# A change to a kernel

A Trainium2 kernel in raw Bass. Each change is traced through the code before it is run; then its result is given, and at the end why.

## The inputs

From the reference program:

~~~python
D_MODEL = 1024
BATCH = 1
SEQ = 512
DEPTH = 2
HEAD_DIM = 64
ROPE_DIM = HEAD_DIM // 4
ROPE_THETA = 500000.0
NORM_EPS = 1e-6
Q_BLOCK = 128
D_FF = 4 * D_MODEL
A_HEADS = 8
A_NOPE = HEAD_DIM - ROPE_DIM
A_KV_RANK = 256
IDX_HEADS = 8
IDX_DIM = 64
TOPK_MAX = 256
B_HEADS = 8
C_HEADS = 16
C_KV_GROUPS = 2
C_HPG = C_HEADS // C_KV_GROUPS
CMP_LEN = 32
CMP_STRIDE = 16
CMP_HIDDEN = 2 * HEAD_DIM
SEL_LEN = 64
SEL_N_MAX = 16
WINDOW = 512
N_BRANCH = 3
FORCE_SCORE = 1e4
AB_WIDTHS = (A_HEADS * HEAD_DIM, A_KV_RANK, ROPE_DIM, IDX_HEADS * IDX_DIM, IDX_DIM, IDX_HEADS,
             B_HEADS * HEAD_DIM, B_HEADS * HEAD_DIM, B_HEADS * HEAD_DIM, B_HEADS)
AB_IN = sum(AB_WIDTHS)
C_WIDTHS = (C_HEADS * HEAD_DIM,) + (C_KV_GROUPS * HEAD_DIM,) * 6 + (C_HEADS * N_BRANCH,)
C_IN = sum(C_WIDTHS)
MIX_WIDTH_AB = (A_HEADS + B_HEADS) * HEAD_DIM
MIX_WIDTH_C = C_HEADS * HEAD_DIM
N_EVEN = (DEPTH + 1) // 2
N_ODD = DEPTH // 2
DEPTH_2 = 1
CHUNK = 64
DA_HEADS = 4
DA_HEAD_DIM = 64
def setup_inputs(seed=0):
    out = dict(first_inputs(seed))
    for name, value in second_inputs(seed + 1).items():
        if name != "x":
            out[name + "_2"] = value
    return out
def setup_inputs(seed=0):
    import zlib
    import numpy as np
    out = dict(_drawn_inputs(seed))
    spreads = {}
    factors = {'a_kv_norm': 5.487,
     'a_kidx_norm': 2.954,
     'c_pe_k': 25.96,
     'c_pe_v': 5.017,
     'qn_g_2': 8.0,
     'kn_g_2': 5.425,
     'lam_q1_2': 5.761,
     'lam_k1_2': 5.164,
     'lam_q2_2': 10.753,
     'lam_k2_2': 2.804,
     'subln_g_2': 15.058,
     'sb_out_g_2': 13.511,
     'b_router_g_2': 21.704,
     'b_router_e_2': 23.264,
     'g_ffn_2': 5.74}
    for name, (base, spread) in spreads.items():
        noise = np.random.default_rng([zlib.crc32(name.encode()), seed]).standard_normal(out[name].shape)
        drawn = base * np.exp(spread * noise) if base else spread * noise
        out[name] = __import__('jax').numpy.asarray(drawn.astype(out[name].dtype))
    for name, factor in factors.items():
        out[name] = (out[name] * factor).astype(out[name].dtype)
    return out
~~~

## The kernel

This version passes the check below. Parts that the changes do not touch are left out, as marked.

~~~python
from contextlib import ExitStack
import numpy as np
import concourse.bass as bass
from concourse import mybir
from concourse.alu_op_type import AluOpType as ALU
F32 = mybir.dt.float32
I32 = mybir.dt.int32
U32 = mybir.dt.uint32
ACT = mybir.ActivationFunctionType
AX = mybir.AxisListType
P = 128
T = 512
# ... lines 13 to 15 left out
NB = T // P
D_FF = 4096
FT = D_FF // P
# ... lines 19 to 27 left out
NE, NG, EPG = 32, 4, 8
# ... lines 29 to 39 left out
N_AB, N_C, N_2, N_O = 24, 16, 24, 8
CH_AB = 0
CH_ABO = CH_AB + N_AB
# ... lines 43 to 46 left out
CH_2 = CH_M1 + 2 * FT
CH_2O = CH_2 + N_2
N_CH = CH_2O + N_O
SINGLE = ((CH_AB + 18) // 2, (CH_C + 6) // 2)
FORGET, INDEX = slice(96, 104), slice(104, 112)
MLP = [("up", 0), ("up", 1), ("down", 0), ("up", 2), ("down", 1), ("up", 3), ("down", 2), ("down", 3)]
SCALED = {"ab": 0, "m0": N_AB, "c": N_AB + FT, "m1": N_AB + FT + N_C, "2": N_AB + 2 * FT + N_C, "end": N_AB + 2 * FT + N_C + N_2}
PAIRS = {"ab": 0, "abo": 4, "m0": 8, "h0": 12, "c": 28, "co": 32, "m1": 36, "h1": 40, "2": 56, "2o": 60}
def shape_constants():
# ... lines 56 to 58 left out
    c["ident"] = np.eye(P)
# ... lines 60 to 117 left out
        self.at, w = {}, 0
# ... lines 119 to 135 left out
def lay_out(i):
# ... lines 137 to 151 left out
    def ml(l):
        up, down = chunks(i["mlp_w1"][l]), chunks(i["mlp_w2"][l]).reshape(KT, FT // KT, P, -1)
        return [up[KT * q:KT * (q + 1)] if kind == "up" else down[:, q] for kind, q in MLP]
# ... lines 155 to 210 left out
        self.bank, self.filled, self.emptied = bank, filled, emptied
        self.n, self.at = 0, {}
# ... lines 213 to 215 left out
        self.at[name] = self.n
class Core:
# ... lines 218 to 227 left out
    def sb(self, name, shape, dt=F32, stack=None):
        self.names += 1
        return (stack or self.stack).enter_context(self.nc.sbuf_tensor(f"{name}_{self.names}", shape, dt)).ap()
    def const(self, name):
        return self.cpack.view(self.consts, name)
    def vec(self, name):
        return self.vpack.view(self.vecs, name)
def signals(k):
    s = k.s
    s.new("x_in0", "x_in1", "x_in2", "x_in3", "vecs_in", "consts_in", "tables_in", *(f"ring_in{j}" for j in range(RING)))
    s.new("gains_in", "eps_ready", "u_ready", "h_ready", "prod_done", "first_out", "shared", "combined", "ws_ready", "us_ready", "scaled")
# ... lines 239 to 242 left out
    s.new("idx_done", "idx_read", "idx_added")
    s.new("lg_done", "masked", "exp_done", "t_done", "turned0", "turned1")
    s.new("c_lg_done", "c_masked", "c_exp_done", "c_scaled", "c_t_done", "c_turned0", "c_turned1", "c_weighed")
# ... lines 246 to 248 left out
    s.new("d_lg_done", "d_masked", "d_exp_done", "d_mixed", "d_t_done", "d_turned0", "d_turned1")
    s.new("z_done", "z_read", "z_read_w", "z_least", "z_log", "sp_ready", "later_done", "z_less", "a_ready", "o_normed")
def buffers(k):
# ... lines 252 to 263 left out
    k.bank = [k.stack.enter_context(nc.psum_tensor(f"bank{b}", [P, T], F32)).ap() for b in range(8)]
    k.ch6 = Channel(k.bank[6], k.s["filled6"], k.s["emptied6"])
    k.ch7 = Channel(k.bank[7], k.s["filled7"], k.s["emptied7"])
# ... lines 267 to 274 left out
    with ExitStack() as st:
        soft_buffers(k, st)
        k.y = sb("y_ab", [P, N_AB + 1, T], stack=st)
# ... lines 278 to 284 left out
        k.add = k.y[:, BV + 2:BV + 5, :]
# ... lines 286 to 320 left out
    with ExitStack() as st:
        soft_buffers(k, st)
        k.y2 = sb("y_2", [P, N_2, T], stack=st)
# ... lines 324 to 335 left out
    k.hscr = nc.dram_tensor("h_tokens", [2 * T, D // 2], F32, kind="Internal").ap()
    k.yscr = nc.dram_tensor("y_pairs", [4 * T, D // 2], F32, kind="Internal").ap()
    k.scr = nc.dram_tensor("bias_scratch", [4, P * LV], F32, kind="Internal").ap()
# ... lines 339 to 346 left out
    k.ET = [k.et[:, b, :] for b in range(2)]
    k.on2 = k.sb("o_tokens", [P, 2, T], stack=st)
    k.on = [k.on2[:, b, :].rearrange("p (b d) -> p b d", d=P) for b in range(2)]
def program(nc, t, cpack, vpack, out):
    with ExitStack() as stack:
        k = Core(nc, t, cpack, vpack, out, stack)
        signals(k)
        buffers(k)
        k.act_own, k.dve_own = Chain(k.s["act_chain"]), Chain(k.s["dve_chain"])
        tensor_program(k)
        scalar_program(k)
        vector_program(k)
        sync_program(k)
        moe_buffers(k)
        moe(k)
AQ, AQI, BQ, BK, CKV, MI, BV = 0, 4, 8, 12, 16, 18, 20
KC, VC, KS, KW, VS, VW, GL, SPARE, CQ = 0, 1, 2, 3, 4, 5, 6, 7, 8
DQ, DK, DV, SQ, SK, SV = 0, 4, 8, 12, 16, 20
ROPED = {n: i + 1 for i, n in enumerate(
    ["mi"] + [("aqi", m) for m in range(4)] + [("aq", m) for m in range(4)] + ["kc", "ks", "kw"] + [("cq", m) for m in range(8)])}
FOX = [("fox", m, b) for m in range(4) for b in range(NB)]
DSA = [("dsa", m, b) for m in range(4) for b in range(NB)]
SOFT = FOX + DSA
NSA = [(m, x, b) for m in range(8) for x in range(2) for b in range(NB)]
DA = [(h, b) for h in range(4) for b in range(NB)]
def logits_bank(k, n, a):
    return k.bank[2 * (n % 2) + a]
def causal(k, b):
    return k.const("causal")[:, T - P * (b + 1):T]
def tensor_program(k):
    pe, s = k.pe, k.s
    pe_project(k, CH_AB, N_AB, "ab", lambda: pe_sums(k, "norm_a0", 1))
    pe_ab_prepare(k)
    pe_index(k)
    pe_soft(k)
    pe_out(k, CH_ABO, "abo", (2, 3, 0, 1))
    pe_mlp(k, CH_M0, 0, lambda: pe_sums(k, "norm_m0", 2))
    pe_project(k, CH_C, N_C, "c", lambda: pe_sums(k, "norm_a1", 3))
    pe_nsa(k)
    pe_out(k, CH_CO, "co")
    pe_mlp(k, CH_M1, 1, lambda: pe_sums(k, "norm_m1", 4))
    pe_project(k, CH_2, N_2, "2", lambda: pe_fin_sums(k))
    pe_2_prepare(k)
# ... lines 390 to 395 stand in the diff
    for i in range(count):
        n = len(k.square_free)
        pe.wait_ge(s["square_ready"], n + 1)
        ins = pe.matmul(ch.bank, k.const(weights), k.sqp[n % 2], start=i == 0, stop=i == count - 1)
        if i < count - 1:
            ins.then_inc(s["square_used"], 1)
            k.square_used += 1
            k.square_free.append((s["square_used"], k.square_used))
    ch.end(ins, name)
    k.square_free.append((ch.filled, ch.n))
def pe_sums(k, name, n):
    pe, s, ch = k.pe, k.s, k.ch7
    pe.wait_ge(s["consts_in"], 16)
    pe.wait_ge(s["sums_ready"], 7 * n)
    pe.wait_ge(ch.emptied, ch.n)
    ch.end(pe.matmul(ch.bank, k.const("ones"), k.sums, start=True, stop=True), name)
def pe_fin_sums(k):
    pe, s, ch = k.pe, k.s, k.ch6
    pe_sums(k, "norm_fin", 5)
    pe.wait_ge(s["sums_ready_g"], 7)
    pe.wait_ge(ch.emptied, ch.n)
    ch.end(pe.matmul(ch.bank, k.const("ones"), k.sumg, start=True, stop=True), "norm_a2")
OPENING = [c // 2 for c in (CH_AB, CH_ABO, CH_M0, CH_C, CH_CO, CH_M1, CH_2, CH_2O)]
def block_parts(k, n):
    at = {1: 0, 6: 2, 7: 4, 5: 6, 2: 1, 4: 3, 3: 5} if n in OPENING else {1: 0, 6: 1, 7: 2, 5: 3, 2: 4, 4: 5, 3: 6}
    return {p: k.bank[4 * (n % 2) + h // 2][:, h % 2 * HT:(h % 2 + 1) * HT] for p, h in at.items()}
def pairs_before(n):
    return n - sum(m < n for m in SINGLE)
def halves(w):
    v = w.rearrange("p (k two) m -> p two k m", two=2)
    return v[:, 0, :, :], v[:, 1, :, :]
def pe_block(k, c, tile, sums, at=None, order=(0, 1, 2, 3), mid=None, among=None):
    pe, s, n = k.pe, k.s, c // 2
    if n in SINGLE:
        pe_single(k, c, tile, sums)
        return
    part = block_parts(k, n)
    a11, a12 = halves(k.ring[c % RING])
    a21, a22 = halves(k.ring[(c + 1) % RING])
    s1, s2, s4 = k.ws[n % 2]
    t1, t2, t4 = sums
    if n >= 2:
        pe.wait_ge(s["combined"], 2 * (n - 1))
    if n % 2:
        for ch in k.channels:
# ... lines 441 to 457 left out
        for at, (bank, w, x) in enumerate(four):
# ... lines 459 to 483 left out
def pe_single(k, c, tile, sums):
# ... lines 485 to 487 left out
    pe.wait_ge(s["combined"], 2 * (n - 1))
    if n % 2:
        for ch in k.channels:
            pe.wait_ge(ch.emptied, ch.n)
    pe.wait_ge(s[f"ring_in{c % RING}"], 16 * (c // RING + 1))
    pe.wait_ge(s[f"ring_in{(c + 1) % RING}"], 16 * ((c + 1) // RING + 1))
    for j in range(4):
        ins = pe.matmul(left, even[:, j, :], tile(2 * j)[:, 0:HT], start=j == 0, stop=j == 3)
    ins.then_inc(s["prod_done"], 1)
    for j in range(4):
        ins = pe.matmul(top, odd[:, j, :], tile(2 * j + 1)[:, 0:HT], start=j == 0, stop=j == 3)
    ins.then_inc(s["prod_done"], 1)
    for j in range(4):
        ins = pe.matmul(bottom, even[:, j, :], sums[0][:, j, :], start=j == 0, stop=False)
    ins.then_inc(s["prod_done"], 1)
    for j in range(4):
        pe.matmul(bottom, odd[:, j, :], tile(2 * j + 1)[:, HT:T], start=False, stop=j == 3).then_inc(s["prod_done"], 1)
def pe_project(k, first, n, name, mid):
    for j in range(0, n, 2):
        pe_block(k, first + j, lambda kk: k.u[:, kk, :], k.us[name], None if j else PAIRS[name], mid=None if j else mid,
                 among=(lambda part: pe_c_among(k, j // 2, part)) if name == "c" and j in (4, 8, 12) else None)
def pe_out(k, first, name, order=(0, 1, 2, 3)):
    for j in range(0, N_O, 2):
        pe_block(k, first + j, lambda kk: k.u[:, kk, :], k.us[name], None if j else PAIRS[name], order)
def pe_mlp(k, first, layer, mid):
    pe, s = k.pe, k.s
    for i, (kind, q) in enumerate(MLP):
        for j in range(0, KT, 2):
            c = first + KT * i + j
            if kind == "up":
                start = i == 0 and j == 0
                pe_block(k, c, lambda kk: k.um[:, kk, :], k.us[f"m{layer}"], PAIRS[f"m{layer}"] if start else None, mid=mid if start else None)
            else:
                if j == 0:
                    pe.wait_ge(s["us_ready"], 4 * (PAIRS[f"h{layer}"] + 4 * (q + 1)))
                pe_block(k, c, lambda kk: k.hs[q % 2][:, kk, :], k.us["h"][q % 2])
def pe_rope(k, ch, name, src):
    pe = k.pe
    pe.wait_ge(ch.emptied, ch.n)
    ch.end(pe.matmul(ch.bank, k.const("swap"), src, start=True, stop=True), ("rope", name))
def pe_turn(k, ch, name, tiles):
    pe = k.pe
    pe.wait_ge(ch.emptied, ch.n)
    for m, src in enumerate(tiles):
        ins = pe.transpose(ch.bank[:, m * P:(m + 1) * P], src, k.const("ident"))
    ch.end(ins, name)
def pe_ab_prepare(k):
# ... lines 535 to 540 stand in the diff
    pe_turn(k, k.ch6, "w_idx", [y[:, MI, b * P:(b + 1) * P] for b in range(NB)])
    for b in range(NB):
        pe_turn(k, k.channels[(b + 1) % 2], ("v_fox", b), [y[:, BV + m, b * P:(b + 1) * P] for m in range(4)])
    pe.wait_ge(s["ki_normed"], 1)
    pe_rope(k, k.ch7, "mi", mi)
    pe.wait_ge(s["roped"], ROPED["mi"])
    pe.wait_ge(k.ch7.emptied, k.ch7.n)
    k.ch7.end(pe.matmul(k.ch7.bank, k.const("dup"), mi, start=True, stop=True), "ki")
    pe_rope(k, k.ch6, ("aqi", 0), y[:, AQI, :])
    pe.wait_ge(s["wu_in"], 80)
    pe.wait_ge(s["ck_ready"], 2)
def pe_k_dsa(k, m):
    pe, y, ch = k.pe, k.y, k.ch7
    pe.wait_ge(ch.emptied, ch.n)
    for r in range(2):
        pe.matmul(ch.bank, k.wuk[r][m // 2][:, m % 2 * P:(m % 2 + 1) * P], y[:, CKV + r, :], start=r == 0, stop=False)
    ch.end(pe.matmul(ch.bank, k.const("sel_rope"), y[:, MI, :], start=False, stop=True), ("k_dsa", m))
def pe_v_dsa(k, b):
    pe, y, ch = k.pe, k.y, k.ch7
    pe.wait_ge(ch.emptied, ch.n)
    for r in range(2):
        ins = pe.matmul(ch.bank, y[:, CKV + r, b * P:(b + 1) * P], k.wuv[:, r, :], start=r == 0, stop=r == 1)
    ch.end(ins, ("v_dsa", b))
def pe_index(k):
    pe, s = k.pe, k.s
    pe.wait_ge(k.ch7.emptied, k.ch7.at["ki"])
    ki = k.kd[:, 3, :]
    n = 0
    for m in range(4):
        if m in (1, 2):
# ... lines 571 to 576 stand in the diff
            for a in range(2):
                r = slice(a * HD, (a + 1) * HD)
                if n >= 4:
                    pe.wait_ge(s["idx_read"], n - 3)
                pe.matmul(k.bank[2 + n % 4][:, 0:P * (b + 1)], q[r, b * P:(b + 1) * P], ki[r, 0:P * (b + 1)],
                          start=True, stop=True).then_inc(s["idx_done"], 1)
# ... lines 583 to 594 stand in the diff
            pe_rope(k, k.ch7, ("aq", m), k.y[:, AQ + m, :])
        if m in (1, 2) and at == 0:
            pe_k_dsa(k, m + 1)
        if m < 4 and at == 2:
            pe_v_dsa(k, m)
        if 0 <= step - 2 < len(SOFT):
            pe_soft_turn(k, step - 2)
        if 0 <= step - 3 < len(SOFT):
            pe_soft_values(k, step - 3)
        if m < 4 and at == 3:
            pe_row(k, m, 0)
        if 0 <= step - 4 < len(SOFT) and SOFT[step - 4][2] == NB - 1:
            pe_store(k, step - 4)
def pe_row(k, h, q):
    pe, s, ch = k.pe, k.s, k.ch7
    w = T if q == 0 else LV - T
    pe.wait_ge(s["tables_in"], 16)
    pe.wait_ge(s["vecs_in"], 16)
    pe.wait_ge(ch.emptied, ch.n)
    ch.end(pe.matmul(ch.bank[:, 0:w], k.vec("rel")[0:BUCKETS, h * P:(h + 1) * P],
                     k.const("buckets")[0:BUCKETS, q * T:q * T + w], start=True, stop=True), ("row", h, q))
def pe_soft_logits(k, n):
    pe, s = k.pe, k.s
    kind, m, b = SOFT[n]
    if n >= 2:
        pe.wait_ge(s["masked"], 2 * (n - 1))
    if kind == "fox":
        for a in range(2):
            r = slice(a * HD, (a + 1) * HD)
            pe.matmul(logits_bank(k, n, a)[:, 0:P * (b + 1)], k.y[r, BQ + m, b * P:(b + 1) * P], k.y[r, BK + m, 0:P * (b + 1)],
                      start=True, stop=False)
        for a in range(2):
            r = gate_rows(m, a, 2)
            pe.matmul(logits_bank(k, n, a)[:, 0:P * (b + 1)], k.fls[r, m // 2, b * P:(b + 1) * P], k.frs[m // 2][r, 0:P * (b + 1)],
                      start=False, stop=True).then_inc(s["lg_done"], 1)
    else:
        if b == 0:
            pe.wait_ge(s["roped"], ROPED["aq", m])
        for a in range(2):
            r = slice(a * HD, (a + 1) * HD)
            pe.matmul(logits_bank(k, n, a)[:, 0:P * (b + 1)], k.y[r, AQ + m, b * P:(b + 1) * P], k.kd[r, m, 0:P * (b + 1)],
                      start=True, stop=True).then_inc(s["lg_done"], 1)
def gate_rows(m, a, n, first=0):
    at = HD * a + 32 * (m % 2) + first
    return slice(at, at + n)
def pe_soft_turn(k, n):
# ... lines 641 to 649 stand in the diff
        ins.then_inc(s["t_done"], 1)
def pe_soft_values(k, n):
    pe, s, ch = k.pe, k.s, k.ch6
    kind, m, b = SOFT[n]
    v = k.vb if kind == "fox" else k.vd
    pe.wait_ge(ch.emptied, ch.n)
    for a in range(2):
        pe.wait_ge(s[f"turned{a}"], n + 1)
        for j in range(b + 1):
            ins = pe.matmul(ch.bank[:, a * HD:(a + 1) * HD], k.ET[a][:, j * P:(j + 1) * P],
                            v[:, j, m * P + a * HD:m * P + (a + 1) * HD], start=j == 0, stop=j == b)
    ch.end(ins, ("soft", n))
# ... lines 662 to 669 stand in the diff
def pe_c_among(k, i, part):
    pe, s, y = k.pe, k.s, k.yc
    turned = lambda ch, name, j: pe_turn(k, ch, name, [y[:, j, b * P:(b + 1) * P] for b in range(NB)])
    if part == 1:
        pe.wait_ge(s["scaled"], SCALED["c"] + 2 * i)
    if (i, part) == (2, 1):
        pe_rope(k, k.ch7, "kc", y[:, KC, :])
        pe_halves(k, "v", y[:, VC, :])
    if (i, part) == (2, 3):
        pe_rope(k, k.ch7, "ks", y[:, KS, :])
    if (i, part) == (2, 4):
        pe.wait_ge(s["roped"], ROPED["kc"])
        pe_halves(k, "k", y[:, KC, :])
    if (i, part) == (4, 1):
        pe_rope(k, k.ch7, "kw", y[:, KW, :])
        pe_compress(k, "v")
    if (i, part) == (4, 3):
        turned(k.ch7, "tokens0", VS)
        pe_compress(k, "k")
    if (i, part) == (4, 5):
        turned(k.ch7, "tokens1", VW)
    if (i, part) == (6, 1):
        turned(k.ch6, "gates", GL)
        pe_rope(k, k.ch7, ("cq", 0), y[:, CQ, :])
    if (i, part) == (6, 3):
        pe.wait_ge(s["cmp_2_in"], 32)
        pe.wait_ge(s["hid_ready"], 3)
        pe.wait_ge(k.ch6.emptied, k.ch6.n)
        for a in range(2):
            ins = pe.matmul(k.ch6.bank[:, 0:32], k.ck2[:, a, :], k.hid[:, a, :], start=a == 0, stop=a == 1)
        k.ch6.end(ins, "k_cmp")
        pe.wait_ge(k.ch7.emptied, k.ch7.n)
        k.ch7.end(pe.matmul(k.ch7.bank[:, 0:HD], k.rep.rearrange("p a n -> p (a n)"), k.cv2, start=True, stop=True), "v_cmp")
def pe_halves(k, n, src):
    ch = k.ch6
    k.pe.wait_ge(ch.emptied, ch.n)
    ch.end(k.pe.matmul(ch.bank, k.const("halves"), src, start=True, stop=True), ("halves", n))
def pe_compress(k, n):
    pe, s, ch = k.pe, k.s, k.ch6
    pe.wait_ge(s[f"cmp_{n}_in"], 16)
    pe.wait_ge(s[f"win_{n}"], 1)
    pe.wait_ge(ch.emptied, ch.n)
    for l in range(CMP_LEN // 2):
        ins = pe.matmul(ch.bank[:, 0:64], k.cw1[n][:, l, :], k.xg[n][:, l, :, :].rearrange("p a n -> p (a n)"),
                        start=l == 0, stop=l == CMP_LEN // 2 - 1)
    ch.end(ins, ("hid", n))
def pe_nsa(k):
    pe, s = k.pe, k.s
    pe.wait_ge(s["combined"], 2 * (CH_C // 2 + N_C // 2 - 1))
    for step in range(len(NSA) + 5):
        if step < len(NSA):
            pe_nsa_logits(k, step)
        if step == 0:
            pe.wait_ge(s["scaled"], SCALED["c"] + N_C)
        m, at = divmod(step, 8)
        if m < 8 and at == 0:
            pe_cmp_logits(k, m)
        if 0 <= step - 3 < len(NSA):
            pe_nsa_turn(k, step - 3)
        if m < 8 and at == 4:
            pe_cmp_turn(k, m)
        if m < 7 and at == 5:
            pe.wait_ge(s["scaled"], SCALED["c"] + CQ + m + 2)
            pe_rope(k, k.ch7, ("cq", m + 1), k.yc[:, CQ + m + 1, :])
        if m < 8 and at == 6:
            pe_cmp_values(k, m)
        if 0 <= step - 4 < len(NSA) and NSA[step - 4][2] == NB - 1:
            pe_nsa_values(k, step - 4)
def pe_nsa_logits(k, n):
    pe, s = k.pe, k.s
    m, x, b = NSA[n]
    if n >= 2:
        pe.wait_ge(s["c_masked"], 2 * (n - 1))
    if n % 8 == 0:
        pe.wait_ge(s["roped"], ROPED["cq", m])
    for a in range(2):
        r = slice(a * HD, (a + 1) * HD)
        pe.matmul(logits_bank(k, n, a)[:, 0:P * (b + 1)], k.yc[r, CQ + m, b * P:(b + 1) * P], k.yc[r, (KS, KW)[x], 0:P * (b + 1)],
                  start=True, stop=True).then_inc(s["c_lg_done"], 1)
def pe_nsa_turn(k, n):
# ... lines 750 to 758 stand in the diff
        ins.then_inc(s["c_t_done"], 1)
def pe_nsa_values(k, n):
    pe, s, ch = k.pe, k.s, k.ch6
    m, x, b = NSA[n]
    for a in range(2):
        pe.wait_ge(s[f"c_turned{a}"], n + 1)
    for j in range(NB):
        for a in range(2):
            r = slice(a * HD, (a + 1) * HD)
            ins = pe.matmul(ch.bank[r, j * P:T], k.vcs[x][:, j, r], k.ceT[x][a][:, j, j * P:T],
                            start=False, stop=x == 1 and j == NB - 1)
    if x == 1:
        ch.end(ins, ("nsa", m))
    else:
        ins.then_inc(s["c_weighed"], 1)
def pe_cmp_logits(k, m):
    pe, ch = k.pe, k.ch7
    pe.wait_ge(ch.emptied, ch.n)
    for b in range(NB):
        ins = pe.matmul(ch.bank[:, b * 64:(b + 1) * 64], k.yc[:, CQ + m, b * P:(b + 1) * P], k.kc.rearrange("p a n -> p (a n)"),
                        start=True, stop=True)
    ch.end(ins, ("cmp", m))
def pe_cmp_turn(k, m):
    pe, s, ch = k.pe, k.s, k.ch7
    flat = k.pc.rearrange("p a n -> p (a n)")
    pe.wait_ge(s["cmp_weights"], m + 1)
    pe.wait_ge(ch.emptied, ch.n)
    for h in range(2):
        ins = pe.transpose(ch.bank[:, h * P:(h + 1) * P], flat[:, h * P:(h + 1) * P], k.const("ident"))
    ch.end(ins, ("cmpT", m))
def pe_cmp_values(k, m):
    pe, s = k.pe, k.s
    pe.wait_ge(k.ch7.emptied, k.ch7.at["cmpT", m])
    pe.wait_ge(k.ch6.emptied, k.ch6.n)
    for b in range(NB):
        v = k.vcd[:, 2 * (b % 2):2 * (b % 2) + 2, :].rearrange("p a d -> p (a d)")
        pe.matmul(k.ch6.bank[:, b * P:(b + 1) * P], v, k.pcT[:, b // 2, :], start=b == 0, stop=False)
def pe_o_norm(k, t):
    pe, s, ch = k.pe, k.s, k.ch7
    n = len(k.square_free)
    pe.wait_ge(s["square_ready"], n + 1)
    pe.wait_ge(ch.emptied, ch.n)
    ch.end(pe.matmul(ch.bank, k.const("ones" if t < 4 else "pair_ones"), k.sqp[n % 2], start=True, stop=True), ("o2", t))
# ... lines 802 to 807 stand in the diff
        pe.wait_ge(s["qk_square"], i + 1)
        pe.wait_ge(ch.emptied, ch.n)
        ch.end(pe.matmul(ch.bank, k.const("pair_ones"), k.qsq[i], start=True, stop=True), ("qk", i))
        if i >= 4:
            pe_turn(k, k.turns[i % 2], ("v_da", i - 4), [y[:, DV + m, (i - 4) * P:(i - 3) * P] for m in range(4)])
    for b in range(NB):
        pe_turn(k, k.turns[b % 2], ("v_sb", b), [y[:, SV + m, b * P:(b + 1) * P] for m in range(4)])
    pe.wait_ge(s["qk_normed"], 8)
def pe_da(k):
    for step in range(len(DA) + 4):
        if step < len(DA):
            pe_da_logits(k, step)
        if 0 <= step - 2 < len(DA):
            pe_da_turn(k, step - 2)
        if 0 <= step - 3 < len(DA):
            pe_da_values(k, step - 3)
        if 0 <= step - 4 < len(DA) and DA[step - 4][1] == NB - 1:
            pe_da_store(k, step - 4)
def pe_da_logits(k, n):
    pe, s = k.pe, k.s
    h, b = DA[n]
    if n >= 2:
        pe.wait_ge(s["d_masked"], 2 * (n - 1))
    for a in range(2):
        r = slice(a * HD, (a + 1) * HD)
        pe.matmul(logits_bank(k, n, a)[:, 0:P * (b + 1)], k.y2[r, DQ + h, b * P:(b + 1) * P], k.y2[r, DK + h, 0:P * (b + 1)],
                  start=True, stop=True).then_inc(s["d_lg_done"], 1)
# ... lines 835 to 845 stand in the diff
    ins.then_inc(s["d_t_done"], 1)
def pe_da_values(k, n):
    pe, s, ch = k.pe, k.s, k.ch6
    h, b = DA[n]
    pe.wait_ge(s[f"d_turned{n % 2}"], n // 2 + 1)
    pe.wait_ge(ch.emptied, ch.n)
    for j in range(b + 1):
        ins = pe.matmul(ch.bank[:, 0:P], k.ET[n % 2][:, j * P:(j + 1) * P], k.vda[:, j, h * P:(h + 1) * P],
                        start=j == 0, stop=j == b)
    ch.end(ins, ("da", n))
def pe_da_store(k, n):
    pe, ch = k.pe, k.ch7
    h, b = DA[n]
    pe.wait_ge(k.ch6.emptied, k.ch6.at["da", n])
    pe.wait_ge(ch.emptied, ch.n)
    for j in range(NB):
        ins = pe.transpose(ch.bank[:, j * P:(j + 1) * P], k.on[h % 2][:, j, :], k.const("ident"))
    ch.end(ins, ("da_store", h))
SB_AT = {0: (0, 0), 1: (1, 0), 3: (1, 3 * P), 2: (2, 0)}
SB_BLOCKS = ((0,), (1, 3), (2,))
SB_IN, SB_BACK = (1, 2, 0), (2, 1, 0)
SB_HEADS = 8
SP_MOST = 30.0
O_SQUARE = (0, 1, 2, 3, 4, 5, 7, 9)
SB_STEPS = O_SQUARE[-1] + 2
def sb_block(tiles, j, first=0):
    g, at = SB_AT[j]
    return tiles[g][:, at + P * (first - j) if first else at:at + T - P * j]
def pe_sb(k):
    for step in range(SB_STEPS):
        if step < SB_HEADS:
            pe_sb_logits(k, step)
        if 0 <= step - 1 < SB_HEADS:
            pe_sb_later(k, step - 1)
        if step - 1 in O_SQUARE:
            pe_o_norm(k, O_SQUARE.index(step - 1))
        if step >= 3 and step % 2 and step - 2 < SB_HEADS:
            pe_sb_values(k, (step - 3) // 2)
def pe_sb_logits(k, n):
    pe, s, y = k.pe, k.s, k.y2
    m, a = divmod(n, 2)
    r = slice(a * HD, (a + 1) * HD)
    for g in SB_IN:
# ... lines 889 to 908 left out
    pe, s, ch = k.pe, k.s, k.ch6
# ... lines 910 to 916 left out
def scalar_program(k):
# ... lines 918 to 926 left out
    act_project(k, CH_AB, N_AB, k.y, lambda: act_root(k, "norm_a0", k.ch7, k.ch7.bank, k.rs, D))
# ... lines 928 to 937 left out
    act_sum(k, CH_2 - N_O, 4, k.u, None)
    act_project(k, CH_2, N_2, k.y2, lambda: act_fin_roots(k))
# ... lines 940 to 972 left out
def act_project(k, first, n, y, root):
    for j in range(0, n, 2):
# ... lines 975 to 979 left out
        if first == CH_2 and 2 <= j <= 8:
# ... lines 981 to 984 left out
    act, s, ch = k.act, k.s, k.ch7
    log, mean = k.rt
    act.wait_ge(ch.filled, ch.at["norm_fin"])
    act.activation(log, ch.bank, ACT.Ln, bias=k.eps, scale=1.0 / D).then_inc(ch.emptied, 1)
# ... lines 989 to 997 left out
def act_sum(k, first, nth, dst, gain):
    act, s = k.act, k.s
    for i in range(N_O // 2):
# ... lines 1001 to 1003 left out
        for t, at in ((2 * i + 1, 1), (2 * i, 2)):
            act.wait_ge(s["combined"], 2 * n + at)
# ... lines 1006 to 1016 left out
def act_mlp(k, first, layer, root):
    act, s = k.act, k.s
    for i, (kind, q) in enumerate(MLP[:-1]):
        for j in range(0, KT, 2):
            c = first + KT * i + j
            if kind == "up":
                act.wait_ge(s["h_ready"], FT * layer + KT * q + j)
            act_first(k, c, k.rc[0][:, 0:HT] if kind == "up" else k.m1[c // 2 % 2])
            if i == 0 and j == 0:
                root()
            if kind == "up":
# ... lines 1028 to 1045 left out
def act_index(k):
    act, s = k.act, k.s
    n = 0
    for m in range(4):
        if m in (1, 2):
            act_take(k, k.ch7, ("k_dsa", m - 1), k.kd[:, m - 1, :], k.ch7.bank)
        for b in (1, 2, 3):
            for a in range(2):
# ... lines 1054 to 1057 left out
                act.activation(k.E[n % 6][:, 0:w], k.bank[2 + n % 4][:, 0:w], ACT.Relu).then_inc(s["idx_read"], 1)
# ... lines 1059 to 1062 left out
    at = P * (10 * a + b * (b + 1) // 2)
# ... lines 1064 to 1067 left out
def act_exps(k, n, b, masked, done, tile=wide_tile):
    act, s = k.act, k.s
    neg, total, inv = soft_columns(k, n)
    for a in range(2):
        e = tile(k, n, b, a)
        act.wait_ge(s[masked], 2 * n + a + 1)
        act.activation(e, e, ACT.Exp, bias=neg[:, a:a + 1], scale=-1.0, accum_out=total[:, a:a + 1]).then_inc(s[done], 1)
def act_soft(k):
    act, s = k.act, k.s
    for step in range(len(SOFT) + 4):
        m, at = divmod(step, 4)
# ... lines 1079 to 1084 left out
        if step < len(SOFT):
            act_exps(k, step, SOFT[step][2], "masked", "exp_done")
        n = step - 2
        if 0 <= n < len(SOFT):
            w = P * (SOFT[n][2] + 1)
# ... lines 1090 to 1098 left out
        if 0 <= n < len(SOFT) and SOFT[n][2] == NB - 1:
            kind, m, b = SOFT[n]
            act_take(k, k.ch7, ("store", kind, m), k.u[:, m + (4 if kind == "fox" else 0), :], k.ch7.bank)
# ... lines 1102 to 1116 left out
    act, s, ch, x = k.act, k.s, k.ch6, k.xg[n]
# ... lines 1118 to 1129 left out
    for step in range(len(NSA) + 5):
        m, at = divmod(step, 8)
# ... lines 1132 to 1171 left out
    for step in range(len(DA) + 4):
# ... lines 1173 to 1185 left out
    for step in range(SB_STEPS):
# ... lines 1187 to 1197 left out
        if step in O_SQUARE:
# ... lines 1199 to 1224 left out
def vector_program(k):
# ... lines 1226 to 1236 left out
    dve_project(k, CH_AB, N_AB, k.y, "norm_a0")
# ... lines 1238 to 1249 left out
    dve_sum(k, CH_2 - N_O, 4, k.u, "2", 32)
    dve_project(k, CH_2, N_2, k.y2, "norm_a2")
# ... lines 1252 to 1259 left out
    before = 4 * pairs_before(n)
# ... lines 1261 to 1306 left out
def dve_outputs(k, c, first, second, mid=None):
# ... lines 1308 to 1317 left out
    dve.tensor_tensor(second[:, 0:HT], u3, part[4], ALU.add).then_inc(s["combined"], 1)
def dve_last_output(k, c, first):
# ... lines 1320 to 1322 left out
    dve.tensor_tensor(first[:, HT:T], first[:, HT:T], block_parts(k, n)[3], ALU.add).then_inc(s["combined"], 1)
def dve_single(k, c, first):
# ... lines 1325 to 1328 left out
    dve.tensor_tensor(first[:, HT:T], first[:, 0:HT], bottom, ALU.add).then_inc(s["combined"], 1)
    dve.wait_ge(s["combined"], 2 * n + 1)
    dve.tensor_tensor(first[:, 0:HT], first[:, 0:HT], top, ALU.add).then_inc(s["combined"], 1)
# ... lines 1332 to 1334 left out
def dve_project(k, first, n, y, name):
    dve, s = k.dve, k.s
    for j in range(0, n, 2):
# ... lines 1338 to 1343 left out
        if c // 2 in SINGLE:
            dve_single(k, c, y[:, j, :])
            dve.wait_ge(s["root_ready"], k.root_at[name])
            dve.wait_ge(s["combined"], 2 * (c // 2) + 2)
# ... lines 1348 to 1352 left out
        dve.wait_ge(s["combined"], 2 * (c // 2) + 1)
        dve_scaled(k, y[:, j + 1, :], first == CH_2 and SQ <= j < SK)
        dve_last_output(k, c, y[:, j, :])
        dve.wait_ge(s["combined"], 2 * (c // 2) + 2)
        dve_scaled(k, y[:, j, :], first == CH_2 and SQ <= j < SK)
# ... lines 1358 to 1369 left out
    dve, s, ch = k.dve, k.s, k.ch6
# ... lines 1371 to 1380 left out
def dve_add(k, c, j):
# ... lines 1382 to 1399 left out
    dve.tensor_tensor(second[:, top], second[:, top], part[4], ALU.add).then_inc(s["combined"], 1)
    dve.wait_ge(own.sem, e)
    dve.wait_ge(s["prod_done"], 7 * n + 7)
    dve.tensor_tensor(first[:, bottom], first[:, bottom], part[3], ALU.add).then_inc(s["combined"], 1)
# ... lines 1404 to 1419 left out
def dve_mlp(k, first, layer, name):
    dve, s = k.dve, k.s
    behind = None
    for i, (kind, q) in enumerate(MLP[:-1]):
        for j in range(0, KT, 2):
# ... lines 1425 to 1431 left out
            if kind == "up":
# ... lines 1433 to 1435 left out
                dve.wait_ge(s["combined"], 2 * (c // 2) + 1)
                dve.scalar_tensor_tensor(k.rc[1], k.rc[1], 0.0, k.rs, ALU.max, ALU.mult).then_inc(s["scaled"], 1)
                dve_last_output(k, c, k.rc[0])
                dve.wait_ge(s["combined"], 2 * (c // 2) + 2)
# ... lines 1440 to 1487 left out
def dve_index(k):
    dve, s = k.dve, k.s
    n = 0
    last = {}
    for m in range(4):
        if m < 3:
            dve_rope(k, k.ch6, ("aqi", m + 1), k.y[:, AQI + m + 1, :])
        for b in (1, 2, 3):
            for a in range(2):
                acc = k.add[:, b - 1, 0:P * (b + 1)]
                if b in last:
                    dve.wait_ge(s["idx_added"], last[b])
                dve.wait_ge(s["idx_read"], n + 1)
# ... lines 1501 to 1503 left out
                last[b] = n
def dve_masks(k, n, b, mask, done, read, free, scale, tile=wide_tile):
    dve, s, w = k.dve, k.s, P * (b + 1)
    neg, total, inv = soft_columns(k, n)
    for a in range(2):
# ... lines 1509 to 1511 left out
        dve.tensor_tensor_reduce(tile(k, n, b, a), logits_bank(k, n, a)[:, 0:w], mask, -scale, 3.0e38,
# ... lines 1513 to 1520 left out
        at[b] = own.link(dve.match_replace(scores, top, scores, TAKEN))
    else:
        at[b] = own.link(dve.max(top, scores))
def dve_soft(k):
# ... lines 1525 to 1527 left out
    for step in range(len(SOFT) + 4):
# ... lines 1529 to 1534 left out
        if step < len(SOFT):
            kind, m, b = SOFT[step]
            mask = causal(k, b) if kind == "fox" or b == 0 else k.add[:, b - 1, 0:P * (b + 1)]
            free = (s["t_done"], 2 * (step - 3) + 1, 1) if step >= 3 else None
            dve_masks(k, step, b, mask, "lg_done", "masked", free, SCALE)
        m, at = divmod(step, 4)
        if m < 4 and at == 1:
            dve_rope(k, k.ch7, ("aq", m), k.y[:, AQ + m, :])
        for half in range(2):
# ... lines 1544 to 1546 left out
            for _ in range(3):
# ... lines 1548 to 1550 left out
        for j, at in ((2, 22), (3, 23), (0, 29), (1, len(SOFT) + 3)):
            if step == at:
                dve_soft_inputs(k, j)
def dve_soft_inputs(k, j):
    kind, m = ("dsa", 2 * j + 1) if j < 2 else ("fox", 2 * j - 3)
    k.dve.wait_ge(k.ch7.emptied, k.ch7.at["store", kind, m])
    dve_input_sums(k, lambda t: k.u[:, t, :], k.us["abo"], j)
def dve_soft_turned(k, n):
    dve, s = k.dve, k.s
    if 0 <= n < len(SOFT):
        w = P * (SOFT[n][2] + 1)
# ... lines 1562 to 1567 left out
def dve_soft_out(k, n):
    dve, s, own = k.dve, k.s, k.dve_own
    if 0 <= n < len(SOFT):
        kind, m, b = SOFT[n]
# ... lines 1572 to 1574 left out
        if b == 0 and pair >= 2:
            kind2, m2, b2 = SOFT[NB * (pair - 2)]
# ... lines 1577 to 1640 left out
    for step in range(len(NSA) + 5):
        m, at = divmod(step, 8)
# ... lines 1643 to 1659 left out
def dve_nsa_scale(k, n):
# ... lines 1661 to 1665 left out
    for a in range(2):
        e, q = sized_tile(k, n, b, a), 6 * m + 3 * a + 1 + x
        dve.tensor_scalar(e, e, inv[:, a:a + 1], k.gt[:, b, q:q + 1], ALU.mult, ALU.mult).then_inc(s["c_scaled"], 1)
# ... lines 1669 to 1715 left out
    for step in range(len(DA) + 4):
# ... lines 1717 to 1735 left out
def dve_da_mix(k, n):
# ... lines 1737 to 1745 left out
    dve.scalar_tensor_tensor(e0, e0, inv[:, 0:1], e1, ALU.mult, ALU.subtract).then_inc(s["d_mixed"], 1)
def dve_sb(k):
    for step in range(SB_STEPS):
# ... lines 1749 to 1806 left out
def sync_program(k):
# ... lines 1808 to 1810 left out
    for c in range(N_CH):
# ... lines 1812 to 1827 left out
        if c == CH_ABO + RING - 1:
            sp.wait_ge(s["combined"], CH_ABO)
# ... lines 1830 to 1850 left out
        if c == CH_2 + RING:
# ... lines 1852 to 1854 left out
def moe_buffers(k):
# ... lines 1856 to 1859 left out
    s.new("h_turned", "h_copied0", "h_copied1", "h_stored", "x_turned", "x_copied0", "x_copied1")
# ... lines 1861 to 1870 left out
    k.S = k.sqp[1].rearrange("p (b t) -> p b t", b=NB)
# ... lines 1872 to 1928 left out
    landed, before = piece_in(k, g % SLOTS)
# ... lines 1930 to 1932 left out
    landed, before = piece_in(k, g % SLOTS)
    k.pe.wait_ge(landed, before + 16 * (g // SLOTS + 1))
def moe_sync(k):
    sp, s = k.sp, k.s
    sp.wait_ge(s["o_normed"], 8)
    sp.dma_start(k.wr, k.t["router"]).then_inc(s["router_in"], 16)
    for g, (e, i) in enumerate(ORDER):
        if g == PAIRS_AT:
            sync_pairs(k)
        if g == SLOTS - LATE:
            sp.wait_ge(s["prod_done"], 7 * N_CH // 2)
        if g == SLOTS - 3:
            sp.wait_ge(s["combined"], N_CH)
        if g == SLOTS - 2:
            for b in range(NB):
                sp.wait_ge(s["h_copied0"], b + 1)
                sp.wait_ge(s["h_copied1"], b + 1)
                sp.dma_start(k.hscr.rearrange("(t a) d -> t (a d)", a=2)[b * P:(b + 1) * P, :], k.htok[b]).then_inc(s["h_stored"], 16)
            sp.wait_ge(s["routed"], 1)
            sp.wait_ge(s["h_turned"], 2 * NB)
        if TURN[e, i] >= SLOTS:
            sp.wait_ge(s["w_used"], TURN[e, i] - SLOTS + 1)
        load_piece(k, e, i)
def sync_pairs(k):
    sp, s = k.sp, k.s
    for j in range(SETS):
        sp.wait_ge(s[f"scattered{j}"], 16 * len(range(j, NE - LAST, SETS)))
    y = k.yscr.rearrange("(t c) d -> t (c d)", c=4)
    for b in range(NB):
        g = PAIRS_AT + b
        sp.wait_ge(s["w_used"], g - SLOTS + 1)
        sp.dma_start(k.w[g % SLOTS], y[b * P:(b + 1) * P, :]).then_inc(s[f"pairs_in{b}"], 16)
def moe_tensor(k):
    pe, s = k.pe, k.s
    pe_route(k)
    for b in range(NB):
        for h in range(2):
            if b >= 2:
                pe.wait_ge(s[f"h_copied{h}"], b - 1)
            elif b == 1 and h == 1:
                pe.wait_ge(k.ch7.emptied, k.ch7.n)
            for kk in range(4):
                ins = pe.transpose(k.bank[4 + 2 * (b % 2) + h][:, kk * P:(kk + 1) * P], k.um[:, 4 * h + kk, b * P:(b + 1) * P], k.const("ident"))
# ... lines 1976 to 1981 stand in the diff
              start=False, stop=True).then_inc(s["counted"], 1)
# ... lines 1983 to 1994 stand in the diff
    pe.wait_ge(s["router_in"], 16)
    for kk in range(KT):
        if kk == 0:
            pe.wait_ge(s["combined"], 2 * (N_CH // 2 - 1))
            pe.wait_ge(s["u_ready"], 46)
        if kk == KT - 2:
            pe.wait_ge(s["sums_ready"], 7 * 6)
            pe.wait_ge(ch.emptied, ch.n)
            for b in range(NB):
                ins = pe.matmul(ch.bank[:, 4 * b:4 * b + 4], k.sums[:, b * P:(b + 1) * P], k.const("ones")[:, 0:4], start=True, stop=True)
            ch.end(ins, "norm_ffn")
            pe.wait_ge(s["u_ready"], 48)
        for b in range(NB):
            ins = pe.matmul(k.bank[b][:, 0:NG + NE], k.um[:, kk, b * P:(b + 1) * P], k.wr[:, kk, :], start=kk == 0, stop=kk == KT - 1)
    ins.then_inc(s["routed"], 1)
AHEAD, X_TURN = 3, 4
TOKEN_BANKS = (3, 6)
def pe_tokens(k, b):
    pe, s = k.pe, k.s
    for h in range(2):
        if b:
            pe.wait_ge(s[f"x_copied{h}"], b)
        for kk in range(4):
            ins = pe.transpose(k.bank[TOKEN_BANKS[h]][:, kk * P:(kk + 1) * P], k.x[:, 4 * h + kk, b * P:(b + 1) * P], k.const("ident"))
        ins.then_inc(s["x_turned"], 1)
def pe_meta(k, e):
    pe, s = k.pe, k.s
    pe.wait_ge(s["slots_ready"], e + 1)
    if e:
        pe.wait_ge(s["idx_ready"], e)
    for b in range(NB):
        ins = pe.matmul(k.bank[7][:, 0:4], k.S[:, b, :], k.meta[:, b, e, :], start=b == 0, stop=b == NB - 1)
    if e >= NE - LAST:
        if e == NE - LAST:
            pe.wait_ge(s["x_copied0"], NB)
            pe.wait_ge(s["x_copied1"], NB)
        else:
            pe.wait_ge(s["last_ready"], e - NE + LAST)
        for b in range(NB):
            turned = pe.transpose(k.bank[6][:, b * P:(b + 1) * P], k.S[:, b, :], k.const("ident"))
        turned.then_inc(s["last_turned"], 1)
    ins.then_inc(s["meta_done"], 1)
def pe_x_turn(k, e):
    pe, s = k.pe, k.s
    pe.wait_ge(s["gathered"], 16 * (e + 1))
    if e:
        pe.wait_ge(s["g_copied"], e)
    for c in range(4):
        ins = pe.transpose(k.bank[0][:, c * P:(c + 1) * P], k.xgat[:, c * P:(c + 1) * P], k.const("ident"))
    ins.then_inc(s["g_turned"], 1)
def pe_up(k, bank, xT, w, kk):
    for a in range(2):
        ins = k.pe.matmul(bank[a * CAP:(a + 1) * CAP, :], xT[:, kk % 4, kk // 4, :], w[:, (2 * (kk % 2) + a) * EH:(2 * (kk % 2) + a + 1) * EH],
                          start=kk == 0, stop=kk == KT - 1)
    return ins
def pe_down(k, bank, hT, w, c):
    for a in range(2):
        ins = k.pe.matmul(bank[a * CAP:(a + 1) * CAP, :], hT[:, c % 2, c // 2, :], w[:, c % 2 * D + a * T:c % 2 * D + (a + 1) * T],
                          start=c == 0, stop=c == EH // P - 1)
    return ins
def pe_expert(k, e):
    pe, s = k.pe, k.s
    if e == NE - 1:
        pe_last(k, e - 2)
    if e < NE:
        if e:
            pe.wait_ge(s["both"], e)
        pe.wait_ge(s["g_copied"], e + 1)
        for i in range(4):
            wait_piece(k, e, i)
            for kk in (2 * i, 2 * i + 1):
                ins = pe_up(k, k.bank[2], k.xT[e % 2], k.w[piece(k, e, i)], kk)
            ins.then_inc(s["w_used"], 1)
    if e:
        if e >= 2:
            pe.wait_ge(s["hidT_done"], e - 1)
        pe.wait_ge(s["hid_done"], e)
        for c in range(2):
            ins = pe.transpose(k.bank[4][:, c * P:(c + 1) * P], k.hN[:, c * P:(c + 1) * P], k.const("ident"))
        ins.then_inc(s["hid_turned"], 1)
    if e + 1 < NE:
        pe_x_turn(k, e + 1)
    if e + AHEAD < NE:
        pe_meta(k, e + AHEAD)
    if e == NE:
        pe_last(k, e - 2)
    if e:
        pe.wait_ge(s["hidT_done"], e)
# ... lines 2083 to 2088 stand in the diff
            ins.then_inc(s["w_used"], 1)
LAST_BANKS = ((1, 3), (6, 7))
def pe_last(k, e):
    pe, s, q = k.pe, k.s, e - NE + LAST
    pe.wait_ge(s["o_done"], e + 1)
    pe.wait_ge(s["last_ready"], LAST)
    pe.wait_ge(s["idx_ready"], NE)
    for b in range(NB):
        for a in range(2):
            i = 2 * (NB * q + b) + a
            r = slice(a * CAP, (a + 1) * CAP)
            if i >= 4:
                pe.wait_ge(s["last_done"], i - 3)
            ins = pe.matmul(k.bank[LAST_BANKS[b % 2][a]], k.ST[q][r, b * P:(b + 1) * P], k.oN[e % SETS][r, :], start=True, stop=True)
            ins.then_inc(s["last_out"], 1)
def moe_scalar(k):
    act, s = k.act, k.s
    act_root(k, "norm_ffn", k.ch7, k.ch7.bank[:, 0:4 * NB], k.rtok, D)
    act.wait_ge(s["prod_done"], 7 * N_CH // 2)
    act.wait_ge(s["root_ready"], k.root_at["norm_ffn"])
    for b in range(NB):
        if b == 1:
            act.wait_ge(s["route_shifted"], 1)
            act.activation(k.four[1], k.four[1], ACT.Exp).then_inc(s["route_exp"], 1)
            act.wait_ge(s["route_shifted"], 2)
            act.activation(k.eight[1], k.eight[1], ACT.Exp).then_inc(s["route_exp"], 1)
        for h in range(2):
            act.wait_ge(s["h_turned"], 2 * b + h + 1)
            act.activation(k.htok[b][:, h * T:(h + 1) * T], k.bank[4 + 2 * (b % 2) + h], ACT.Copy,
                           scale=k.rtok[:, 4 * b:4 * b + 1]).then_inc(s[f"h_copied{h}"], 1)
    act.wait_ge(s["h_stored"], 16 * NB)
    half = EH // 2
    sig = k.sig[:, 0:half]
    for e in range(NE + 1):
        if e == 0:
            act_gathered(k, 0)
        if e < NE:
            act.wait_ge(s["w_used"], up_used(e))
            if e:
                act.wait_ge(s["hid_done"], e)
            act.activation(sig, k.bank[2][:, 0:half], ACT.Exp, scale=-1.0).then_inc(s["sig_exp"], 1)
            act.wait_ge(s["sig_exp"], e + 1)
            act.activation(sig, sig, ACT.Ln, bias=1.0).then_inc(s["sig_log"], 1)
# ... lines 2132 to 2194 left out
        dve.tensor_tensor(k.prod, k.prod, k.bank[2][:, half:EH], ALU.mult).then_inc(s["both"], 1)
# ... lines 2196 to 2254 left out
    before = k.hN[:, 0:(NB + 1) * NE].rearrange("p (b e) -> p b e", e=NE)
# ... lines 2256 to 2334 left out
def fallback(k, e, c):
# ... lines 2336 to 2353 left out
    for b in range(NB):
        ins = pe.transpose(k.bank[6][:, b * P:(b + 1) * P], k.S[:, b, :], k.const("ident"))
# ... lines 2356 to 2379 left out
    for cc in range(2):
        ins = pe.transpose(k.bank[4][:, cc * P:(cc + 1) * P], hN[:, cc * P:(cc + 1) * P], k.const("ident"))
# ... lines 2382 to 2388 left out
    act.activation(o, k.bank[5], ACT.Copy, scale=mt[:, 2:3]).then_inc(s["f_act"], 1)
# ... lines 2390 to 2407 left out
def kernel(**inputs):
# ... lines 2409 to 2415 left out
    t = {n: nc.dram_tensor("in_" + n, a.shape, mybir.dt.from_np(a.dtype), kind="ExternalInput").ap() for n, a in arrays.items()}
    out = nc.dram_tensor("out", [T, D], F32, kind="ExternalOutput").ap()
# ... lines 2418 to 2420 left out
~~~

## The check

Each version is built for the chip and then run in the instruction-level simulator with its race detector on. The run must end, and the outputs must be finite and agree with the reference within bounds. A version can fail by a data race, a semaphore race, a deadlock, NaN or inf, wrong values, a read of memory that it has not written, or a refusal by the build. The simulator fills memory that was never written with NaN and refuses most reads of bytes that still belong to an earlier tile.

## Change 1, to the kernel above

~~~diff
--- before.py
+++ after.py
@@ -390,6 +390,12 @@
     pe_da(k)
     pe_sb(k)
     pe_out(k, CH_2O, "2o")
+def pe_keep(k, bank, n):
+    for _ in range(n):
+        k.pe.matmul(bank[:, T - P:T], k.const("ident"), k.const("ident"), start=True, stop=True)
+def pe_keep_other(k, last, n):
+    k.pe.wait_ge(k.s["combined"], 2 * last)
+    pe_keep(k, k.bank[4 * ((last + 1) % 2)], n)
 def pe_squares(k, name, count, weights):
     pe, s, ch = k.pe, k.s, k.ch7
     pe.wait_ge(ch.emptied, ch.n)
@@ -535,6 +541,7 @@
     pe, s, y = k.pe, k.s, k.y
     ck = [y[:, CKV + r, :] for r in range(2)]
     mi = y[:, MI, :]
+    pe_keep_other(k, (CH_AB + N_AB) // 2 - 1, 7)
     pe.wait_ge(s["scaled"], SCALED["m0"])
     pe_squares(k, "norm_kv", 2, "ones")
     pe_squares(k, "norm_ki", 1, "pair_ones")
@@ -571,6 +578,9 @@
             pe_k_dsa(k, m - 1)
         if m < 3:
             pe_rope(k, k.ch6, ("aqi", m + 1), k.y[:, AQI + m + 1, :])
+        if m:
+            pe.wait_ge(s["idx_read"], n - 3)
+            pe_keep(k, k.bank[2 + n % 4], 3 if m < 3 else 6)
         pe.wait_ge(s["roped"], ROPED["aqi", m])
         q = k.y[:, AQI + m, :]
         for b in (1, 2, 3):
@@ -583,12 +593,17 @@
                 n += 1
 def pe_soft(k):
     pe, s = k.pe, k.s
+    pe.wait_ge(s["idx_read"], 22)
+    pe_keep(k, k.bank[2], 5)
     pe.wait_ge(s["idx_read"], 24)
     pe.wait_ge(s["cum_in"], 16 * 16)
     for step in range(len(SOFT) + 4):
         if step < len(SOFT):
             pe_soft_logits(k, step)
         m, at = divmod(step, 4)
+        if step >= len(SOFT):
+            pe.wait_ge(s["masked"], 2 * min(step - 1, len(SOFT)))
+            pe_keep(k, logits_bank(k, step, 0), 4)
         if 1 <= m <= 4 and at == 0:
             pe_row(k, m - 1, 1)
         if m < 4 and at == 1:
@@ -641,9 +656,11 @@
     pe, s = k.pe, k.s
     kind, m, b = SOFT[n]
     for a in range(2):
-        pe.wait_ge(s["exp_done"], 2 * n + a + 1)
         if n:
             pe.wait_ge(s[f"turned{a}"], n)
+        if kind == "fox" and not a and b % 2 == 0:
+            pe_keep(k, k.bank[4], 4)
+        pe.wait_ge(s["exp_done"], 2 * n + a + 1)
         e = k.E[(2 * n + a) % 6]
         for j in range(b + 1):
             ins = pe.transpose(k.bank[4 + a][:, j * P:(j + 1) * P], e[:, j * P:(j + 1) * P], k.const("ident"))
@@ -662,8 +679,9 @@
 def pe_store(k, n):
     pe, s, ch = k.pe, k.s, k.ch7
     kind, m, b = SOFT[n]
+    pe.wait_ge(ch.emptied, ch.n)
+    pe_keep(k, ch.bank, 6 if kind == "fox" else 2)
     pe.wait_ge(k.ch6.emptied, k.ch6.at["soft", n])
-    pe.wait_ge(ch.emptied, ch.n)
     for j in range(NB):
         ins = pe.transpose(ch.bank[:, j * P:(j + 1) * P], k.on[m % 2][:, j, :], k.const("ident"))
     ch.end(ins, ("store", kind, m))
@@ -750,9 +768,11 @@
     pe, s = k.pe, k.s
     m, x, b = NSA[n]
     for a in range(2):
-        pe.wait_ge(s["c_scaled"], 2 * n + a + 1)
         if n:
             pe.wait_ge(s[f"c_turned{a}"], n)
+        if (n, a) == (1, 0):
+            pe_keep(k, k.bank[4], 8)
+        pe.wait_ge(s["c_scaled"], 2 * n + a + 1)
         e = sized_tile(k, n, b, a)
         for j in range(b + 1):
             ins = pe.transpose(k.bank[4 + a][:, j * P:(j + 1) * P], e[:, j * P:(j + 1) * P], k.const("ident"))
@@ -802,6 +822,7 @@
     k.square_free.append((ch.filled, ch.n))
 def pe_2_prepare(k):
     pe, s, y = k.pe, k.s, k.y2
+    pe_keep_other(k, (CH_2 + N_2) // 2 - 1, 4)
     pe.wait_ge(s["scaled"], SCALED["end"])
     for i in range(8):
         ch = k.channels[i % 2]
@@ -835,11 +856,13 @@
 def pe_da_turn(k, n):
     pe, s = k.pe, k.s
     h, b = DA[n]
-    pe.wait_ge(s["d_mixed"], n + 1)
     if n < 2:
         pe.wait_ge(k.turns[n].emptied, k.turns[n].n)
     if n >= 2:
         pe.wait_ge(s[f"d_turned{n % 2}"], n // 2)
+    if n == 0 or b == 2:
+        pe_keep(k, k.bank[4 + n % 2], 5)
+    pe.wait_ge(s["d_mixed"], n + 1)
     e = k.E[(2 * n) % 6]
     for j in range(b + 1):
         ins = pe.transpose(k.bank[4 + n % 2][:, j * P:(j + 1) * P], e[:, j * P:(j + 1) * P], k.const("ident"))
@@ -1976,6 +1999,8 @@
             ins.then_inc(s["h_turned"], 1)
     n_b = NB * NE
     before = k.hN[:, 0:n_b + NE]
+    pe.wait_ge(s["h_copied0"], NB - 1)
+    pe_keep(k, k.bank[4], 9)
     pe.wait_ge(s["counted_in"], 1)
     pe.matmul(k.bank[1][:, 0:n_b + NE], k.const("ones"), before, start=True, stop=False)
     pe.matmul(k.bank[1][:, 0:n_b], k.const("tri_before"), k.assign[3].rearrange("p b g e -> p (b g e)"),
@@ -1983,12 +2008,14 @@
     pe.wait_ge(s["h_copied0"], NB)
     pe.wait_ge(s["h_copied1"], NB)
     for e in range(AHEAD):
+        pe_keep(k, k.bank[4], 6 if e else 9)
         pe_meta(k, e)
     pe_x_turn(k, 0)
     for e in range(NE + 1):
         pe_expert(k, e)
         if 0 <= e - X_TURN < NB:
             pe_tokens(k, e - X_TURN)
+    pe_keep(k, k.bank[2], 4)
     pe_last(k, NE - 1)
 def pe_route(k):
     pe, s, ch = k.pe, k.s, k.ch7
@@ -2083,6 +2110,8 @@
         if e >= 2:
             pe.wait_ge(s["o_done"], e - 1)
         for i in range(2):
+            if e == NE:
+                pe_keep(k, k.bank[2], (9, 4)[i])
             wait_piece(k, e - 1, 4 + i)
             for c in (2 * i, 2 * i + 1):
                 ins = pe_down(k, k.bank[5], k.hT, k.w[piece(k, e - 1, 4 + i)], c)
~~~

### Trace

**Step 1. The diff by hunk.**
- H1: adds `pe_keep` (n matmuls ident × ident into `bank[:, T - P:T]`, columns 384–511, start and stop) and `pe_keep_other` (wait on `combined`, then bank 0 or 4).
- H2: `pe_ab_prepare` calls it with last = 11, 7 times.
- H3: `pe_index`, for m ≥ 1, waits `idx_read` n − 3 and keeps on bank 2 + n % 4.
- H4: `pe_soft` waits `idx_read` 22, bank 2; steps 32–35 wait `masked`, banks 0 and 2.
- H5: `pe_soft_turn` swaps two waits and keeps on bank 4.
- H6: `pe_store` reorders waits and keeps on ch7's bank.
- H7: `pe_nsa_turn` swaps waits, with bank 4 at n = 1.
- H8: `pe_2_prepare`, last = 103, 4 times.
- H9: `pe_da_turn` moves the `d_mixed` wait and keeps on bank 4 + n % 2.
- H10: MoE waits `h_copied0` 3, bank 4; then keeps before each `pe_meta`; bank 2 before the last `pe_last`.
- H11: `pe_expert`, e = NE, bank 2 before each down piece.

**Step 2. Is the added matmul itself legal?** Its operands are the float32 [128, 128] identity in SBUF, and its output is 128 fp32 columns inside one PSUM bank. The constants are awaited in `pe_sums` (`consts_in`, 16) during the first projection, before every call. The Trainium skill's PSUM page states that a start matmul clears written bits over the whole bank in the quadrants touched. So each keep needs a bank with no open accumulation and no reader in flight on ACT or DVE, whatever the columns; another engine in the same bank and quadrant is a collision.

**Step 3. H2 and H8.** Chunk offsets: CH_ABO 24, CH_M0 32, CH_C 96, CH_CO 112, CH_M1 120, CH_2 184, CH_2O 208, N_CH 216. H2: last = 24/2 − 1 = 11, waits `combined` ≥ 22, bank 4·(12 % 2) = 0. Block 11 is odd and sits in banks 4–7; block 10 held banks 0–3. Could block 10's reads be outstanding at 22? Each block adds two, the single block 9 included, so 22 means blocks 0–10 combined. It is exactly what `pe.wait_ge(s["combined"], 2 * (n - 1))` demands for n = 12 before rewriting those banks. The tail of block 10 shows DVE adding `part[3]` last. The right half of bank 0 holds part 6, which feeds u3 and hence `second`, written with the first increment. H8: last = 103, odd, waits 206, bank 0; block 102 is complete. The next printed writer of bank 0 is PE itself (`pe_soft_logits` or `pe_da_logits` with n = 0).

**Step 4. H3.** Six logits tiles per m, so n = 6, 12, 18 at m = 1, 2, 3. Waits: `idx_read` ≥ 3, 9, 15; banks 2 + 2 = 4, 2, 4. The previous tiles in those banks are 2, 8, 14, and their ACT reads raise `idx_read` to 3, 9, 15. Equality, with no slack and no shortfall. Does the earlier wait hang? Tile n would make the same wait after `roped`; the rope matmul that DVE needs for `("aqi", m + 1)` is already issued above it. At n = 12, ACT's ReLUs 6–8 depend on adds at DVE's m ≤ 1, whose rope inputs were issued at PE's m ≤ 1. That resolves.

**Step 5. H4, the head.** Bank 2 holds tiles 0, 4, …, 20; tile 20's read gives `idx_read` 21, so 22 covers it. Tiles 22 and 23 may still be read, from banks 4 and 5, not bank 2. The wait for 24 follows.

**Step 6. H4, the drain.** Step 32 waits min(31, 32)·2 = 62, bank 0; tile 30 was its last, masked at 61 and 62. Step 33 waits 64, bank 2, tile 31 masked at 63 and 64. Steps 34 and 35 wait 64, banks 0 and 2 again. Can step 33 stall? Mask 31 needs `t_done` about 2·28 + 1 = 57 and 58; turn 28 was issued at PE step 30. DVE's `dve_soft_inputs` at step 29 wants store dsa m = 1, tile 23, issued at PE step 27. Waiting at step s for mask s − 2 is also the distance `pe_soft_logits` keeps, so step 33 is reachable.

**Step 7. H5.** Both old waits remain before the first transpose of each `a`; two waits before one instruction have no order dependence. n = 0 (fox, b = 0): the keep on bank 4 has no `turned0` wait. Is bank 4 still being read? Index tile 22 used it, read at `idx_read` 23; `pe_soft` waited for 24. n = 2: `turned0` ≥ 2 means tile 1's copy has left bank 4. n = 14: `turned0` ≥ 14 likewise. The copy bodies are left out, but the transposes into bank 4 rest on the same semaphore.

**Step 8. H6.** `ch.emptied` ≥ `ch.n` now comes first, so nobody reads bank 7 during the keep; the ch6 wait still precedes the transposes, which read `k.on`. The transposes then rewrite all 512 columns before `ch.end`, so no reader sees the identity product. Both waits existed, and the event counts are unchanged.

**Step 9. H7 and H9.** NSA n = 1, a = 0: `c_turned0` ≥ 1 precedes the keep, so tile 0 has left bank 4. The open group from `pe_cmp_values` lives in bank 6 and its bits are untouched. DA: n = 0 waits `turns[0].emptied`, the guard for bank 4 (the Channel definition is left out, but the transposes to 4 + n have only that guard at n < 2). n = 2 waits `d_turned0` ≥ 1, tile 0; n = 14 waits ≥ 7, tiles 0 to 12. `d_mixed` still comes before the reads of `e`.

**Step 10. H10, possible deadlock.** Transposes for b use banks 4/5, 6/7, 4/5, 6/7. `h_copied0` ≥ 3 means ACT copied b = 2 h = 0 out of bank 4; b = 3 h = 0 is in bank 6. PE now waits before the counting matmul. Could ACT be held at b = 1 by `route_shifted`, needing a count? PE's own b = 3 transposes already waited `h_copied{h}` ≥ 2, which lies after both `route_shifted` waits. ACT's b = 2 h = 0 then needs only `h_turned` ≥ 5, already issued. No cycle. The keeps before `pe_meta` follow `h_copied0` ≥ 4; bank 4's next writer is PE's `hN` transposes, and meta uses bank 7.

**Step 11. H10 and H11, bank 2 at the end.** This is the thinnest guard: columns 384–511 lie in what DVE reads by `k.bank[2][:, half:EH]`. The down loop has four c, so EH = 512 and half = 256. For e = 32 there is no `both` wait. PE does wait `hid_done` ≥ 32 and `hidT_done` ≥ 32 before the keeps. The `hid_done` producer is left out; `hN` is the hidden product, and ACT waits `hid_done` before rewriting `sig`, so it comes after the gate is consumed. `k.prod` must include the bank 2 factor before it becomes the hidden value, so `both` 32 precedes it. The open group is in bank 5; `pe_last` uses 1, 3, 6, 7; `pe_tokens` uses 3 and 6. The final keep has the same predecessors.

**Step 12. Semaphores.** No increment is added. Each new wait uses a counter whose visible increments come from one engine (`combined` and `masked` from DVE, `idx_read` and `h_copied0` from ACT), at thresholds matching completed instructions.

**Step 13. Weighing.** No fault was reached. The riskiest access is the bank 2 keep at e = NE; `pe.wait_ge(s["hid_done"], e)` closes it, subject to unseen DVE lines. The other keeps sit behind a wait that also frees the bank for real work. The forecast is a pass.

Verdict before the run: it passes the check (chance of passing: 92 in 100).

### Result

The version passed the check. It also gave the right result on a Trainium2 chip.

## Why change 1 passed

A near version failed with a data race:

~~~text
PsumBankConflict: PSUM bank conflict (core 0): DVE READ(bank7) and the earlier PE WRITE(bank7) both use PSUM bank 7, partitions 0-31, and nothing orders them: the earlier instruction is PE instruction #332 and engine DVE is only synchronized with PE instructions through #325.
Prior Instruction I-448 :  PE Matmult out=[dt.float32@bank7_set+384:[[512, 128], [1, 128]]] in=[dt.float32@consts_13_set:[[5005, 128], [1, 128]], dt.float32@consts_13_set:[[5005, 128], [1, 128]]] start_tensor_calc=True stop_tensor_calc=True tile_size=(128, 128) tile_position=(0, 0) 
[cut]
~~~

From that version to this one (the hunks that bear on the fault; 8 others are left out):

~~~diff
--- before.py
+++ after.py
@@ -394,4 +394,7 @@
     for _ in range(n):
         k.pe.matmul(bank[:, T - P:T], k.const("ident"), k.const("ident"), start=True, stop=True)
+def pe_keep_other(k, last, n):
+    k.pe.wait_ge(k.s["combined"], 2 * last)
+    pe_keep(k, k.bank[4 * ((last + 1) % 2)], n)
 def pe_squares(k, name, count, weights):
     pe, s, ch = k.pe, k.s, k.ch7
@@ -539,6 +542,5 @@
     ck = [y[:, CKV + r, :] for r in range(2)]
     mi = y[:, MI, :]
-    pe.wait_ge(k.ch7.emptied, k.ch7.n)
-    pe_keep(k, k.ch7.bank, 7)
+    pe_keep_other(k, (CH_AB + N_AB) // 2 - 1, 7)
     pe.wait_ge(s["scaled"], SCALED["m0"])
     pe_squares(k, "norm_kv", 2, "ones")
@@ -821,6 +823,5 @@
 def pe_2_prepare(k):
     pe, s, y = k.pe, k.s, k.y2
-    pe.wait_ge(k.ch6.emptied, k.ch6.n)
-    pe_keep(k, k.ch6.bank, 4)
+    pe_keep_other(k, (CH_2 + N_2) // 2 - 1, 4)
     pe.wait_ge(s["scaled"], SCALED["end"])
     for i in range(8):
~~~

The easiest place to break is the seven fillers at the top of `pe_ab_prepare`, issued while DVE may still be combining block 11. Block 11 is odd, so its products lie in banks 4–7, and `block_parts` puts part 3 in bank 7. DVE reads it last, in `dve_last_output`.

The near version waited only on `k.ch7.emptied`, then wrote bank 7. That counter follows channel events, not block products. Its message shows PE #332 writing `bank7_set+384`, and DVE synchronized only through PE #325. The gap of seven equals the seven fillers. The count agrees: at four matmuls per product, eleven blocks of seven products give 308, single block 9 gives 16 and `pe_sums` gives one, so #325 is block 11's last matmul and #326 to #332 are these fillers. The printed part of the message does not name DVE's instruction. Part 3 is in the bank's left half and the filler at columns 384–511. The message and the Trainium skill's PSUM page both count a conflict by bank and quadrant, not by column.

Here `pe_keep_other` waits `combined` ≥ 2·11 = 22, so blocks 0–10 are finished. It then writes bank 4·(12 % 2) = 0, which block 11 does not use. `pe_2_prepare` does the same with 206 and bank 0, beside block 103. Elsewhere each filler follows a wait that frees its bank, for example `turned0` before the bank 4 filler for n > 0.

The trace in hindsight. Step 3 decided it: last = 11, wait 22, bank 0, with block 11 in banks 4–7. No step's conclusion is found false, though the `pe_cmp_values` group that step 9 calls open is not yet begun: the NSA filler comes at step 4 of `pe_nsa` and that group at step 6. Step 8 says the `ch.emptied` wait means nobody reads bank 7. That is incomplete rather than wrong in its outcome, since block products in bank 7 are outside that counter; the earlier `pe.wait_ge(s["scaled"], SCALED["m0"])`, value 24, covers block 11. Step 13 ranked the bank 2 filler at e = NE as riskiest, while the near run failed where a channel wait stood in for a block wait. Steps 4, 6, 7, 9 and 11 lean partly on left-out ACT or DVE lines: `idx_added` use, mask waits, turn copies, `k.turns` and the `hid_done` producer. The pass settles these doubts for the checked run.

To carry over. When filler matmuls are added to a PSUM bank that serves both a channel and block products, check that the wait covers every reader of that bank, whatever the columns. An `emptied` count raised before the block products are read says nothing of them.
